# A change to a kernel

A Trainium2 kernel in raw Bass. Each change is traced through the code before it is run; then its result is given, and at the end why.

## The inputs

From the reference program:

~~~python
D_MODEL = 1024
BATCH = 1
SEQ = 512
DEPTH = 2
N_A_LAYERS = DEPTH // 2
N_B_LAYERS = DEPTH - N_A_LAYERS
HEAD_DIM = 64
EPS = 1e-6
ROPE_THETA = 10000.0
MLSTM_HEADS = 4
MLSTM_DV = (3 * D_MODEL // 4) // MLSTM_HEADS
MLSTM_DQK = MLSTM_DV // 2
MLSTM_QK_W = MLSTM_HEADS * MLSTM_DQK
MLSTM_V_W = MLSTM_HEADS * MLSTM_DV
MLSTM_CHUNK = 64
GATE_SOFTCAP = 15.0
M_INIT = -1e30
SWA_Q_HEADS = (3 * D_MODEL // 4) // HEAD_DIM
SWA_KV_HEADS = 4
SWA_Q_W = SWA_Q_HEADS * HEAD_DIM
SWA_KV_W = SWA_KV_HEADS * HEAD_DIM
SWA_WINDOW = 128
MEM_TOKENS = 256
MEM_HEADS = 4
MEM_HEAD_DIM = (D_MODEL // 4) // MEM_HEADS
MEM_W = MEM_HEADS * MEM_HEAD_DIM
A_IN_W = 2 * MLSTM_QK_W + 2 * MLSTM_V_W + 2 * MLSTM_HEADS + MEM_W
B_IN_W = SWA_Q_W + MEM_W
MIX_W = MLSTM_V_W + MEM_W
D_FF = ((8 * D_MODEL // 3 + 255) // 256) * 256
CHUNK = 64
Q_BLOCK = 128
N_MIXERS = 2
HEAD_DIM_2 = 128
N_MEM = 256
MEM_WIDTH = MEM_HEADS * HEAD_DIM_2
MIX_WIDTH = 2 * D_MODEL
CONV_WIDTH = MIX_WIDTH - MEM_WIDTH
def setup_inputs(seed=0):
    out = dict(first_inputs(seed))
    for name, value in second_inputs(seed + 1).items():
        if name != "x":
            out[name + "_2"] = value
    return out
def setup_inputs(seed=0):
    import zlib
    import numpy as np
    out = dict(_drawn_inputs(seed))
    spreads = {}
    factors = {'sinks_b': 6.921,
     'mem_ln_g_2': 7.032,
     'mem_ln_b_2': 8.0,
     'a_conv_b_2': 8.0,
     'a_ln_g_2': 6.067,
     'a_ln_b_2': 8.0,
     'a_post_b_2': 3.908,
     'b_w_mkv_2': 4.938,
     'b_post_b_2': 5.681}
    for name, (base, spread) in spreads.items():
        noise = np.random.default_rng([zlib.crc32(name.encode()), seed]).standard_normal(out[name].shape)
        drawn = base * np.exp(spread * noise) if base else spread * noise
        out[name] = __import__('jax').numpy.asarray(drawn.astype(out[name].dtype))
    for name, factor in factors.items():
        out[name] = (out[name] * factor).astype(out[name].dtype)
    return out
~~~

## The kernel

This version passes the check below. Parts that the changes do not touch are left out, as marked.

~~~python
import math
import numpy as np
import concourse.bass as bass
from concourse import mybir
F32 = mybir.dt.float32
F32R = mybir.dt.float32r
I32 = mybir.dt.int32
ALU = mybir.AluOpType
AF = mybir.ActivationFunctionType
AX = mybir.AxisListType
P = 128
D = 1024
KB = D // P
SEQ = 512
NT = SEQ // P
MEMT = 2
MEM = MEMT * P
# ... lines 18 to 21 left out
LH, LQK, LV = 4, 96, 192
A_IN = 2 * LH * LQK + 2 * LH * LV + 2 * LH + 256
A_CHUNK = A_IN // 6
# ... lines 25 to 29 left out
SH, SKV, HD = 12, 4, 64
DFF = 2816
FB = DFF // P
CONVW, TAPS = 1536, 31
CB = CONVW // P
AH = 12
# ... lines 36 to 39 left out
GC_MEM, GC_LNG, GC_LNB = (0, 8), 16, 24
# ... lines 41 to 53 left out
K_ID, K_ONE = 0, 128
K_BLOCK = 256
K_TRI, K_SWA, K_CAUS, K_INV = K_BLOCK, K_BLOCK + 128, K_BLOCK + 384, K_BLOCK + 896
K_END_1 = K_INV + 32
K_ADM, K_DIST, K_SLOPE = K_BLOCK, K_BLOCK + 512, K_BLOCK + 1024
N_CONST = K_SLOPE + AH
# ... lines 60 to 97 left out
U = {key: at for at, key in enumerate(ORDERED)}
# ... lines 99 to 109 left out
    def mark(self, *event, by=1):
        self.n += by
        if event:
            assert event not in self.table, event
            self.table[event] = self.name, self.n
        return self.sem, by
    def so_far(self):
        return self.name, self.n
# ... lines 118 to 120 left out
    def wait_ge(self, name, value):
        if value > self.covered.get(name, 0):
            self.covered[name] = value
            self.engine.wait_ge(self.tallies[name].sem, value)
# ... lines 125 to 127 left out
def staggered(count, delays):
    return [[(s, step - delays[s]) for s in reversed(range(len(delays))) if 0 <= step - delays[s] < count]
            for step in range(count + delays[-1])]
Y_ORDER = [*range(AH, MIXB), *range(AH)]
def build(nc, x_in, mem_in, mem2_in, pos_in, cols_in, rows_in, const_in, weights_in, out, known):
# ... lines 133 to 137 left out
    def after(*event):
        return known["events"][event] if known else ("loaded", 1)
# ... lines 140 to 146 left out
    T, A, V, G = tally("group_full"), tally("act_done"), tally("dve_done"), tally("pool_done")
    PE, ACT, DVE, POOL, SP = (Waits(e, tallies) for e in (pe, act, dve, pool, sp))
    mem_park = nc.dram_tensor("mem_park", (2, P, 2048), F32, kind="Internal").ap()
    at = [16512]
    def place(name, shape, dtype=F32, offset=None):
        size = 4 * int(np.prod(shape[1:]))
        if offset is None:
            offset, at[0] = at[0], at[0] + (size + 31) // 32 * 32
        return nc.alloc_sbuf_tensor_at(name, shape, dtype, offset=offset)
    const = place("const", [P, N_CONST])
# ... lines 157 to 159 left out
    small = place("small", [P, 256])
# ... lines 161 to 165 left out
    small_rows = place("small_rows", [P, 32])
    x_res = place("x_res", [P, NT, D])
    x_base = at[0]
    XH = place("XH", [P, KB, SEQ], F32R)
    XL = place("XL", [P, KB, SEQ], F32R)
# ... lines 171 to 173 left out
    big = at[0]
    BIG = (229344 - big) // 32 * 32
    assert BIG >= 2 * FB * SEQ * 4 + 4096, BIG
    S_buf = [place(f"S{j}", [P, SEQ], offset=x_base + 2048 * j) for j in range(4)]
    T_buf = [place(f"T{j}", [P, SEQ], offset=x_base + 8192 + 2048 * j) for j in range(4)]
# ... lines 179 to 192 left out
    mix_ffn = [[const[:, K_CAUS:K_CAUS + 512], place("mix_ffn0", [P, 512], offset=big + 94336)[:, :],
# ... lines 194 to 197 left out
    mem_kv1 = [place("mem_kv1_0", [P, 2, 2, 256], offset=big + 41088),
               place("mem_kv1_1", [P, 2, 2, 256], offset=big + 90240)]
    m2_parts = [place(f"m2_{part}", [P, KB, MEM], F32R, offset=o) for part, o in (("high", big + 16384), ("low", big + 77952))]
    scr2 = [place(f"scr2_{j}", [P, MEM], offset=big + 86144 + 1024 * j) for j in range(2)]
    m2_keys = place("m2_keys", [P, 1024], offset=big + 40960)
    m2_values = place("m2_values", [P, 1024], offset=big + 86144)
    mem_tok = [place("mem_tok0", [P, MEMT, D], offset=big + 57344), place("mem_tok1", [P, MEMT, D], offset=big + 77952)]
    pos = place("pos", [P, NT], I32, offset=big + 36864)
# ... lines 206 to 211 stand in the diff
    kT = place("kT", [P, 2, SEQ], offset=big + 24576)
    kT_swapped = place("kT_swapped", [P, 2, SEQ], offset=big + 28672)
    qT = place("qT", [P, KB, SEQ], offset=big + 45184)
    Y = place("Y", [P, MIXB, SEQ], offset=big)
# ... lines 216 to 244 left out
    S_dsa = [place(f"Sd{j}", [P, SEQ], offset=o) for j, o in enumerate(
        (misc + 20480, misc + 22528, misc + 24576, row_at + 6144))]
    T_dsa = [place(f"Td{j}", [P, SEQ], offset=row_at + 2048 * j) for j in range(3)]
    silu = [row_b[:, 0:512], row_b[:, 512:1024]]
    bank = [nc.alloc_psum_tensor(f"bank{b}", [P, SEQ], F32) for b in range(8)]
    ident = const[:, K_ID:K_ID + P]
# ... lines 251 to 256 stand in the diff
    def take_bank(ring, *group):
        first, count = {"product": (0, 4), "spare": (4, 4), "all": (0, 8), "beside": (0, 2), "six": (2, 6), "five": (3, 5), "third": (2, 1), "fourth": (3, 1), "jobs": (6, 2), "sums": (7, 1)}[ring]
        b = first + turn.get(ring, 0) % count
        turn[ring] = turn.get(ring, 0) + 1
        if b in held:
            PE.wait_ge(*after("emptied", *held[b]))
        held[b] = group
        banks_of[group] = b
        return bank[b]
    def bank_of(*group):
        return bank[known["banks"][group] if known else 0]
    split, lowered, lowered_pool = [0], [0], [U[A_SLOTS[2]]]
    def load_units_sp():
        for u in range(2, N_UNITS):
# ... lines 271 to 273 left out
            SP.wait_ge("split_lo", u - 1)
# ... lines 275 to 283 left out
    def split_act():
# ... lines 285 to 291 left out
        for q, (s, gain) in enumerate(blocks):
            act.activation(WH[j][:, s], RAW[j][:, s], AF.Copy, scale=gain).then_inc(
                *(hi.mark() if q == len(blocks) - 1 else A.mark("block", u, q)))
        if not blocks:
            act.activation(WH[j][:, :], RAW[j][:, :], AF.Copy).then_inc(*hi.mark())
    def lower_pool():
# ... lines 298 to 300 left out
        pool.tensor_tensor(WL[j][:, :], RAW[j][:, :], WH[j][:, :].bitcast(F32), ALU.subtract).then_inc(*lo.mark())
    def lower_dve(between=()):
# ... lines 303 to 307 left out
        for q, (s, gain) in enumerate(blocks):
            last = q == len(blocks) - 1
# ... lines 310 to 319 left out
    def split_quarter_act(q):
# ... lines 321 to 325 left out
        last = q == 3
# ... lines 327 to 329 left out
    def lower_quarter_dve(q):
        u, j = lowered[0], lowered[0] % 2
        s = slice(q * UNIT // 4, (q + 1) * UNIT // 4)
        last = q == 3
# ... lines 334 to 341 left out
        pe.matmul(ps, ah, bh, start=first, stop=False)
        pe.matmul(ps, ah, bl, start=False, stop=False)
        return pe.matmul(ps, al, bh, start=False, stop=last)
    FEATURE_STEPS = 18
    def feature_step_pe(k, u, n=SEQ, widths=(P, P), first=0, source=None, half=None,
# ... lines 347 to 351 left out
        if k == 0:
            PE.wait_ge("split_lo", u + 1)
        elif k <= 2 * KB:
# ... lines 355 to 362 left out
            if kb == KB - 1 and half != 0:
                mm.then_inc(*(used if c else T).mark("full", u, c))
# ... lines 365 to 367 left out
    def chunk_tile_pe(u, group, t, k0, n, k_blocks, tokens, per_unit=4, first=0, ring="product", last=False):
        ks, j = range(k0, min(k0 + per_unit, k_blocks)), u % 2
        if k0 == 0:
            take_bank(ring, *group, t)
        ps = bank[banks_of[(*group, t)]]
        for kb in ks:
            th, tl, k = tokens(kb)
            tt = slice(first + t * P, first + (t + 1) * P)
            s = slice((kb - k0) * n, (kb - k0 + 1) * n)
            mm = three_passes(ps[:, 0:n], th[:, k, tt], tl[:, k, tt], WH[j][:, s], WL[j][:, s],
                              kb == 0, kb == k_blocks - 1)
        if ks[-1] == k_blocks - 1:
            mm.then_inc(*(used if last else T).mark("full", *group, t))
        elif last:
            mm.then_inc(*used.mark())
    def chunk_unit_pe(u, group, k0, n, k_blocks, tiles, tokens, per_unit=4, first=0, ready=None, ring="product"):
        PE.wait_ge("split_lo", u + 1)
        if ready is not None:
            PE.wait_ge(*after(*ready, min(k0 + per_unit, k_blocks) - 1))
        for t in range(tiles):
            chunk_tile_pe(u, group, t, k0, n, k_blocks, tokens, per_unit, first, ring, t == tiles - 1)
    TAIL = [(0, 0), (1, 0), (0, 1), (1, 1), (2, 0), (3, 0), (2, 1), (3, 1)]
    def chunk_pe(u, group, n, k_blocks, tiles, tokens, per_unit=4, first=0, ready=None):
        for i, k0 in enumerate(range(0, k_blocks, per_unit)):
# ... lines 392 to 397 stand in the diff
        return Y_high, Y_low, kb
    def from_h(kb):
        return HH, HL, kb
    def chunk_out_act(group, tiles, dst, sums=None, units=1):
        for _ in range(units - 1):
            split_act()
        for t in range(tiles):
            ACT.wait_ge(*after("full", *group, t))
            ps = bank_of(*group, t)[:, 0:dst(t).shape[-1]] if known else bank[0]
            if sums is None:
                act.activation(dst(t), ps, AF.Copy).then_inc(*A.mark("emptied", *group, t))
            else:
                act.activation(dst(t), ps, AF.Copy).then_inc(*A.mark())
                ACT.wait_ge(*A.so_far())
                act.activation(ps, ps, AF.Square, scale=1.0 / 32, accum_out=sums(t)).then_inc(
# ... lines 413 to 417 left out
    def first_loads_sp():
# ... lines 419 to 423 left out
        sp.dma_start(const[:, 0:K_BLOCK], const_in[:, 0:K_BLOCK]).then_inc(*loaded_first.mark(by=16))
# ... lines 425 to 429 left out
        sp.dma_start(const[:, K_BLOCK:K_END_1], const_in[:, K_BLOCK:K_END_1]).then_inc(*loaded.mark(by=16))
        sp.dma_start(cols[:, 0:GC_MIXPRE[0]], cols_in[:, 0:GC_MIXPRE[0]]).then_inc(*loaded.mark(by=16))
        sp.dma_start(pos[:, :], pos_in).then_inc(*loaded.mark("constants", by=16))
    def first_loads_pool():
# ... lines 434 to 437 left out
        pool.dma_start(small_rows[:, 0:2 * LH + SH],
                       rows_in[R_GATE:N_ROWS].rearrange("(a n) -> a n", a=1).partition_broadcast(P)
                       ).then_inc(*pooled.mark("small_rows", by=16))
# ... lines 441 to 444 left out
    def root_pool(v, eps, name):
        pool.tensor_tensor(v, v, eps[:, 0:v.shape[-1]] if known else eps, ALU.add).then_inc(*G.mark())
# ... lines 447 to 456 left out
    def turn_tile_pe(name, src, t, ring="spare", halves=range(2)):
# ... lines 458 to 463 left out
    def parts_of_tile_act(name, t, high=None, halves=range(2)):
        high = XH if high is None else high
# ... lines 466 to 470 left out
    def parts_of_tile_dve(name, t, parts=None, halves=range(2)):
        high, low = parts or (XH, XL)
# ... lines 473 to 483 left out
    def mix_squares_act(group, c, t, mix):
        ACT.wait_ge(*after("full", *group, t))
        act.activation(mix(t), bank_of(*group, t)[:, :], AF.Square, scale=1.0 / 32,
                       accum_out=mix_squares[:, c + 2 * t:c + 2 * t + 1]).then_inc(*A.mark("mix_squared", *group, t))
# ... lines 488 to 507 left out
    def tail_pe(name, group, u, k0, k_blocks, tokens, pre):
        for t, b in TAIL:
            if t == 0:
                PE.wait_ge("split_lo", u + b + 1)
            if (t, b) == (3, 1):
                turn_normed_pe(name, 0, pre)
            chunk_tile_pe(u + b, group, t, k0 + 4 * b, 512, k_blocks, tokens, last=t == NT - 1)
        turn_normed_pe(name, 1, pre)
# ... lines 516 to 633 left out
        for kb in range(KB):
# ... lines 635 to 639 left out
        for kb in range(KB):
# ... lines 641 to 661 left out
        for layer in range(2):
# ... lines 663 to 669 left out
        for layer in range(2):
# ... lines 671 to 725 left out
        for kind, shift in ((1, 0.0), (0, 0.25)):
# ... lines 727 to 745 left out
        for kind in (1, 0):
# ... lines 747 to 909 left out
        ps = take_bank("spare", "log_sums")
# ... lines 911 to 922 left out
        act.activation(gates, gates, AF.Tanh, scale=1.0 / SOFTCAP).then_inc(*A.mark())
# ... lines 924 to 926 left out
        act.activation(nlf, e_f, AF.Ln, bias=1.0).then_inc(*A.mark("log_forget"))
# ... lines 928 to 949 left out
    FIRST_JOBS = [(kind, 4 * t + h) for t in range(NT) for kind, h in
                  (("lstm", 0), ("lstm", 1), ("lstm", 2), ("mem", 0), ("mem", 1), ("lstm", 3), ("mem", 2), ("mem", 3))]
    FIRST_PE = staggered(len(FIRST_JOBS), (0, 1, 3, 5))
# ... lines 953 to 956 left out
    def S_of(i, w, layer=0):
        return (S_buf if layer else S_lstm)[i % 4][:, 0:w]
    def T_of(i, w, layer=0):
        ring = T_buf if layer else T_lstm
        return ring[i % len(ring)][:, 0:w]
    def turned(i):
        kind, k = FIRST_JOBS[i]
        return (("turn", "lstm", k), ("lstm_out", k)) if kind == "lstm" else (("turn", "mem", 0, k), ("mem_out", 0, k))
    def last_columns_pe(t, b, q):
        u, kb = U["in_a", 2 * LAST + b], 4 * b + q
# ... lines 967 to 970 left out
        s, tt = slice(q * A_CHUNK, (q + 1) * A_CHUNK), slice(t * P, (t + 1) * P)
        mm = three_passes(bank[banks_of["in_a", LAST, t]][:, 0:A_CHUNK], XH[:, kb, tt], XL[:, kb, tt], WH[u % 2][:, s],
                          WL[u % 2][:, s], kb == 0, kb == KB - 1)
# ... lines 974 to 977 left out
    FIRST_FILL = {first + q: (what, t, b, q) for first, what, t, b in (
# ... lines 979 to 983 left out
        u, kb = U["out", 0, b], 4 * b + q
# ... lines 985 to 989 left out
        s, tt = slice(q * 512, (q + 1) * 512), slice(t * P, (t + 1) * P)
# ... lines 991 to 1045 left out
        turn_tile_pe(("mixed", 0), mixed, t, ring, [half])
    def turn_scores_pe(name, S, w, ring="all"):
        ps = take_bank(ring, "turn", *name)
        for c in range(w // P):
            mm = pe.transpose(ps[:, c * P:(c + 1) * P], S[:, c * P:(c + 1) * P], ident)
        mm.then_inc(*T.mark("full", "turn", *name))
    def turn_scores_act(name, dst, w):
        ACT.wait_ge(*after("full", "turn", *name))
        act.activation(dst, bank_of("turn", *name)[:, 0:w], AF.Copy).then_inc(*A.mark("emptied", "turn", *name))
    def mlstm_act():
        in_a_tile_act(LAST, 0)
        for n in range(max(max(TURN_STEPS), len(FIRST_ACT)) + 1):
            for stage, i in FIRST_ACT[n] if n < len(FIRST_ACT) else []:
                kind, j = FIRST_JOBS[i]
# ... lines 1060 to 1071 left out
                else:
                    ACT.wait_ge(*after("full", "lstm_out", j))
                    ACT.wait_ge(*after("lstm_recip", j))
                    act.activation(mixed[:, t, h * LV:(h + 1) * LV], bank_of("lstm_out", j)[:, 0:LV], AF.Copy,
                                   scale=stat(4, i)).then_inc(*A.mark("emptied", "lstm_out", j))
# ... lines 1077 to 1084 left out
                parts_of_tile_act(("mixed", 0), t, halves=[half])
    def mlstm_dve():
        DVE.wait_ge(*after("emptied", "qk", 2 * LH - 1))
        for n in range(max(max(TURN_STEPS) + 1, len(FIRST_DVE)) + 1):
            for stage, i in FIRST_DVE[n] if n < len(FIRST_DVE) else []:
                kind, j = FIRST_JOBS[i]
# ... lines 1091 to 1123 left out
                parts_of_tile_dve(("mixed", 0), t, halves=[half])
    MEM_JOBS = [(t, h) for t in range(NT) for h in range(4)]
    def memory_job_pe(stage, i, k, layer, qb, ring):
        t, h = MEM_JOBS[k]
        if stage == 0:
            r = slice(64 * (h % 2), 64 * (h % 2) + 64)
            ps = take_bank(ring, "mem", layer, k)
            pe.matmul(ps[:, 0:MEM], qb(h // 2)[r, t * P:(t + 1) * P], mem_kv1[layer][r, 0, h // 2, :], start=True,
                      stop=True).then_inc(*T.mark("full", "mem", layer, k))
        elif stage == 2:
            PE.wait_ge(*after("mem_recip", layer, k))
            turn_scores_pe(("mem", layer, k), S_of(i, MEM, layer), MEM, ring)
        elif stage == 3:
            PE.wait_ge(*after("emptied", "turn", "mem", layer, k))
            ps = take_bank(ring, "mem_out", layer, k)
            for c in range(MEMT):
                mm = pe.matmul(ps[:, 0:64], T_of(i, SEQ, layer)[:, c * P:(c + 1) * P],
                               mem_kv1[layer][:, 1, c, h * 64:(h + 1) * 64], start=c == 0, stop=c == MEMT - 1)
            mm.then_inc(*T.mark("full", "mem_out", layer, k))
    def memory_job_act(stage, i, k, layer, turned_before=()):
        if stage == 0:
            ACT.wait_ge(*after("mem_max", layer, k))
            if turned_before:
                ACT.wait_ge(*after("full", *turned_before))
            act.activation(S_of(i, MEM, layer), bank_of("mem", layer, k)[:, 0:MEM], AF.Exp, bias=stat(1, i), scale=HD ** -0.5,
                           accum_out=stat(2, i)).then_inc(*A.mark("emptied", "mem", layer, k))
        elif stage == 2:
            turn_scores_act(("mem", layer, k), T_of(i, MEM, layer), MEM)
    def memory_job_dve(stage, i, k, layer):
        t, h = MEM_JOBS[k]
        if stage == 0:
            DVE.wait_ge(*after("full", "mem", layer, k))
            dve.tensor_reduce(stat(0, i), bank_of("mem", layer, k)[:, 0:MEM], AX.X, ALU.max).then_inc(*V.mark())
            DVE.wait_ge(*V.so_far())
            dve.tensor_scalar(stat(1, i), stat(0, i), -HD ** -0.5, None, ALU.mult).then_inc(*V.mark("mem_max", layer, k))
        elif stage == 1:
            DVE.wait_ge(*after("emptied", "mem", layer, k))
            dve.reciprocal(stat(4, i), stat(2, i)).then_inc(*V.mark("mem_recip", layer, k))
        elif stage == 3:
            DVE.wait_ge(*after("full", "mem_out", layer, k))
            dve.tensor_scalar(mixed[:, t, 768 + h * 64:832 + h * 64], bank_of("mem_out", layer, k)[:, 0:64], stat(4, i),
                              None, ALU.mult).then_inc(*V.mark("emptied", "mem_out", layer, k))
    head_squares = small[:, 64:80]
    def head_square_act(j):
# ... lines 1168 to 1171 left out
        act.activation(squares_junk[j % 2][:, :], mixed[:, t, h * LV:(h + 1) * LV], AF.Square, scale=LV ** -0.5,
                       accum_out=head_squares[:, j:j + 1]).then_inc(*A.mark("head_squared", j))
    def head_norm_pool():
        for j in range(LH * NT):
            mean_square = head_squares[:, j:j + 1]
            POOL.wait_ge(*after("head_squared", j))
            pool.tensor_scalar(mean_square, mean_square, EPS, None, ALU.add).then_inc(*G.mark())
            POOL.wait_ge(*G.so_far())
            pool.tensor_tensor(mean_square, mean_square, minus_half[:, 0:1], ALU.pow).then_inc(*G.mark("head_root", j))
    def head_norm_dve(j):
        t, h = divmod(j, LH)
        s = slice(h * LV, (h + 1) * LV)
        DVE.wait_ge(*after("head_root", j))
        DVE.wait_ge(*after("head_factor", t))
        dve.scalar_tensor_tensor(out=mixed[:, t, s], in0=mixed[:, t, s], scalar=head_squares[:, j:j + 1],
                                 in1=proj[:, t, COL_O + h * LV:COL_O + (h + 1) * LV], op0=ALU.mult,
                                 op1=ALU.mult).then_inc(*V.mark("head_normed", j))
    def mlstm_pool():
        POOL.wait_ge(*after("m1_squares"))
        load_row_pool("b", R_MLSTM, "mlstm", LH * LV)
# ... lines 1192 to 1240 stand in the diff
            mix_scaled_dve(("out", layer, 0), 0, t, out_mix)
        lower_dve()
        tail_dve(("n1", layer), ("out", layer, 1), (out_mix, last_mix), True)
    def out_first_pool(layer):
        tail_pool(("n1", layer), True)
    def feed_forward_pe(layer):
# ... lines 1247 to 1249 left out
        chunk_pe(U["ffn_out", layer, 0], ("ffn_out", layer, 0), 512, FB, NT, from_h)
        for i in range(4):
            chunk_unit_pe(U["ffn_out", layer, 6 + i], ("ffn_out", layer, 1), 4 * i, 512, FB, NT, from_h)
        tail_pe(("n2", layer), ("ffn_out", layer, 1), U["ffn_out", layer, 10], 16, FB, from_h, False)
    def feed_forward_act(layer):
        if layer:
            ACT.wait_ge(*after("park", 1, "keys"))
        for i in range(FB):
# ... lines 1258 to 1263 left out
            act.activation(HH[:, i, :], silu[i % 2], AF.Copy).then_inc(*A.mark("hidden_high", layer, i))
# ... lines 1265 to 1272 left out
    def feed_forward_dve(layer):
        if layer:
            DVE.wait_ge(*after("park", 1, "values"))
        for i in range(FB):
# ... lines 1277 to 1279 left out
            dve.tensor_tensor(silu[i % 2], silu[i % 2], bank_of(u, 1)[:, :], ALU.mult).then_inc(*V.mark("emptied", u, 1))
            DVE.wait_ge(*after("hidden_high", layer, i))
            dve.tensor_tensor(HL[:, i, :], silu[i % 2], HH[:, i, :].bitcast(F32), ALU.subtract).then_inc(
# ... lines 1283 to 1325 left out
    def turn_all_pe(name, src, blocks, ring="spare"):
# ... lines 1327 to 1335 left out
    def in_b_act():
        for first in range(0, NT, 2):
            for t in range(first, first + 2):
                ACT.wait_ge(*after("full", "kv", t))
                ACT.wait_ge(*after("root", "x", *N2, t))
                act.activation(kv_tok[:, t, :], bank_of("kv", t)[:, :], AF.Copy, scale=x_root[:, t:t + 1]).then_inc(
                    *A.mark("emptied", "kv", t))
            split_act()
        for c in range(2):
# ... lines 1345 to 1350 left out
            for t in range(NT):
                ACT.wait_ge(*after("full", "q", c, t))
                act.activation(q_tok[:, t, 512 * c:512 * c + 512], bank_of("q", c, t)[:, :], AF.Copy,
                               scale=x_root[:, t:t + 1]).then_inc(*A.mark("emptied", "q", c, t))
# ... lines 1355 to 1372 left out
    def rotate_dve(buf, heads, group, first, name, tiles=range(NT), scratch=0):
        n = heads * 32
        for t in tiles:
            DVE.wait_ge(*after("emptied", *group, t))
            v4 = buf[:, t, first * HD:(first + heads) * HD].rearrange("p (h two f) -> p h two f", two=2, f=32)
            x1, x2 = v4[:, :, 0, :], v4[:, :, 1, :]
            cos = rotary[:, 0, t, :].rearrange("p (a f) -> p a f", a=1).to_broadcast([P, heads, 32])
            sin = rotary[:, 1, t, :].rearrange("p (a f) -> p a f", a=1).to_broadcast([P, heads, 32])
            s1 = qT[:, scratch, 0:n].rearrange("p (h f) -> p h f", f=32)
            s2 = qT[:, scratch + 1, 0:n].rearrange("p (h f) -> p h f", f=32)
            dve.tensor_tensor(s1, x1, sin, ALU.mult).then_inc(*V.mark())
            dve.tensor_tensor(s2, x2, sin, ALU.mult).then_inc(*V.mark())
            DVE.wait_ge(*V.so_far())
            dve.tensor_tensor(x1, x1, cos, ALU.mult).then_inc(*V.mark())
            dve.tensor_tensor(x2, x2, cos, ALU.mult).then_inc(*V.mark())
            DVE.wait_ge(*V.so_far())
            dve.tensor_tensor(x1, x1, s2, ALU.subtract).then_inc(*V.mark())
# ... lines 1390 to 1400 stand in the diff
    BESIDE = [(layer, unit, k) for layer in range(2) for unit in range(4)
              for k in range(FEATURE_STEPS if unit < 2 else VALUE_STEPS)]
    QUARTERS = {1 + 2 * q: q for q in range(4)}
    for e, (layer, unit, k) in enumerate(BESIDE):
# ... lines 1405 to 1414 stand in the diff
            return
        layer, unit, k = BESIDE[e]
        u = U["mem2_kv", layer, unit]
        if unit < 2:
            feature_step_pe(k, u, n=MEM, source=m2_parts, ring="beside")
        elif k % 2 == 0:
            t, q, (high, low) = k // KB, k % KB // 2, m2_parts
            kb, s = 4 * (unit - 2) + q, slice(512 * q, 512 * q + 512)
            if k == 0:
                PE.wait_ge("split_lo", u + 1)
            if kb == 0:
                take_bank("beside", "mem2_v", layer, t)
            mm = three_passes(bank[banks_of["mem2_v", layer, t]][:, :], high[:, kb, t * P:(t + 1) * P],
                              low[:, kb, t * P:(t + 1) * P], WH[u % 2][:, s], WL[u % 2][:, s], kb == 0, kb == KB - 1)
            if kb == KB - 1:
                mm.then_inc(*(used if t == MEMT - 1 else T).mark("full", "mem2_v", layer, t))
            elif (t, q) == (MEMT - 1, 3):
                mm.then_inc(*used.mark())
    def beside_act(e):
# ... lines 1434 to 1437 left out
        layer, unit, k = BESIDE[e]
        u = U["mem2_kv", layer, unit]
        if unit < 2 and k in (KB, FEATURE_STEPS - 1):
# ... lines 1441 to 1444 left out
            act.activation(m2_keys[:, MEM * (2 * unit + c):MEM * (2 * unit + c + 1)], bank_of(u, c)[:, 0:MEM],
                           AF.Copy).then_inc(*A.mark("emptied", u, c))
        elif unit == 3 and k % KB == KB - 1:
# ... lines 1448 to 1451 left out
            act.activation(m2_values[:, 512 * t:512 * t + 512], bank_of("mem2_v", layer, t)[:, :], AF.Copy).then_inc(
# ... lines 1453 to 1457 left out
        for layer in range(2):
# ... lines 1459 to 1462 left out
    def sliding_pe():
        for t in range(NT):
            PE.wait_ge(*after("emptied", "q", 1, t))
        turn_all_pe("qT", q_tok, EARLY_BLOCKS[4:])
# ... lines 1467 to 1500 stand in the diff
            return
        t, h = SWA[i - 16]
        g, w = h // 3, band(t)
        r = slice(64 * (h % 2), 64 * (h % 2) + 64)
        keys = kT if h % 2 == g % 2 else kT_swapped
        if (t, h) == (0, 2 * LATE_BLOCKS[0]):
            PE.wait_ge(*after("emptied", "qT", LATE_BLOCKS[-1]))
# ... lines 1508 to 1562 stand in the diff
        memory2_pool()
        park_pool()
    JOB_DELAYS = (1, 3, 4, 5)
    def job_steps(count):
        steps = []
        for step in range(count + 6):
            now = [(s, step - 1 - d) for s, d in ((3, 5), (2, 4), (1, 3), (0, 1)) if 0 <= step - 1 - d < count]
            query = 0 <= step < count
            steps += [now] + ([] if len(now) == 4 and query else [[]])
        return steps
    ATT_SCALE = P ** -0.5
    def second_memory_job(layer, t, h, S_ring, T_ring, i):
        kv = kv2[layer]
        return dict(query=Y[:, AH + h, t * P:(t + 1) * P], keys=kv[:, h * MEM:(h + 1) * MEM], width=MEM,
                    value=lambda c: kv[:, 1024 + 512 * c + h * P:1024 + 512 * c + (h + 1) * P], S=S_ring[i % len(S_ring)],
                    T=T_ring[i % len(T_ring)], out=Y[:, AH + h, t * P:(t + 1) * P], bias=None, rings=(len(S_ring), len(T_ring)))
    def job_pe(stage, name, i, job, ring="spare"):
        w = job["width"]
        if stage == 0:
            ps = take_bank(ring, name, i)
            pe.matmul(ps[:, 0:w], job["query"], job["keys"], start=True, stop=True).then_inc(*T.mark("full", name, i))
        elif stage == 2:
# ... lines 1585 to 1588 left out
            mm.then_inc(*T.mark("full", "turn", name, i))
        elif stage == 3:
            PE.wait_ge(*after("emptied", "turn", name, i))
# ... lines 1592 to 1595 left out
            mm.then_inc(*T.mark("full", "out", name, i))
    def job_act(stage, name, i, job):
        w = job["width"]
        S = job["S"][:, 0:w]
        if stage == 0:
            ACT.wait_ge(*after("job_max", name, i))
            if job["bias"] is None:
                if i >= job["rings"][0]:
                    ACT.wait_ge(*after("full", "turn", name, i - job["rings"][0]))
                act.activation(S, bank_of(name, i)[:, 0:w], AF.Exp, bias=stat(1, i), scale=ATT_SCALE,
                               accum_out=stat(2, i)).then_inc(*A.mark("emptied", name, i))
            else:
                act.activation(S, S, AF.Exp, bias=stat(1, i), accum_out=stat(2, i)).then_inc(*A.mark("exp", name, i))
        elif stage == 1 and name == "mem_a":
            ACT.wait_ge(*after("reciprocal", name, i))
# ... lines 1611 to 1620 left out
    def job_dve(stage, name, i, job):
        w = job["width"]
        S = job["S"][:, 0:w]
# ... lines 1624 to 1632 left out
            dve.tensor_scalar(stat(1, i), stat(0, i), -ATT_SCALE if job["bias"] is None else -1.0, None, ALU.mult).then_inc(
                *V.mark("job_max", name, i))
# ... lines 1635 to 1645 left out
            dve.scalar_tensor_tensor(out=job["S"][:, 0:job["width"]], in0=dist, scalar=slope, in1=chosen, op0=ALU.mult,
                                     op1=ALU.add).then_inc(*V.mark("bias", name, i))
# ... lines 1648 to 1670 left out
    def back_tail_pe(name, tokens, ring, between=()):
# ... lines 1672 to 1833 left out
        for step, now in enumerate(staggered(CB, (0, 2, 3))):
# ... lines 1835 to 1856 left out
        dve.tensor_tensor(conv_in[c][:, PAD:PAD + SEQ], glu_buffer(c), bank_of(u, 0)[:, :], ALU.mult).then_inc(*V.mark("emptied", u, 0))
    def tap_dve(c, k):
        so_far, source = bank[4 + c % 2][:, :], conv_in[c][:, k:k + SEQ]
# ... lines 1860 to 1866 left out
        out, event = (Y[:, c, :], ("convolved", c)) if k == TAPS - 1 else (so_far, ("tap", c, k))
# ... lines 1868 to 1913 left out
        for step, now in enumerate(staggered(CB, (0, 2, 3))):
# ... lines 1915 to 1988 left out
        ps = take_bank("spare", "wi")
# ... lines 1990 to 1993 left out
        ps = take_bank("spare", "values")
# ... lines 1995 to 2070 left out
        steps = FEATURE_STEPS * len(select_units(t))
# ... lines 2072 to 2079 left out
        for event in (("emptied", "values"), ("emptied", "wi"), ("ki_twice",)):
# ... lines 2081 to 2117 left out
    def sparse_jobs():
        jobs = []
        for i in range(4):
            for g in range(3):
                h = 3 * i + g
                for t in range(NT):
                    w, n = (t + 1) * P, 16 * i + 5 * g + t
                    jobs.append(dict(head=h, query=Y[:, h, t * P:(t + 1) * P], keys=dkT[:, 0:w], width=w, value=lambda c: d_val[:, c, :],
                                     S=S_dsa[n % 4], T=T_dsa[n % 3], out=Y[:, h, t * P:(t + 1) * P], rings=(4, 3),
                                     bias=(const[:, K_DIST + 512 - w:K_DIST + 512], const[:, K_SLOPE + h:K_SLOPE + h + 1],
# ... lines 2128 to 2131 left out
    B_JOBS = job_steps(64)
# ... lines 2133 to 2135 left out
    def gate_steps(lag):
        at = {}
        for h in range(AH):
            last = 16 * (h // 3) + 5 * (h % 3) + NT - 1
            step = next(n for n, now in enumerate(B_JOBS) if (3, last) in now) + lag
# ... lines 2141 to 2146 left out
        for event in (("sel", NT - 1), ("kv2", 1), ("emptied", U["b_mem_q", 1], 1)):
# ... lines 2148 to 2218 left out
        for step in staggered(len(GATED_LATE), (0, 1)):
# ... lines 2220 to 2247 left out
    def program_pe():
        in_a_pe()
        mlstm_pe()
        out_first_pe(0)
# ... lines 2252 to 2258 stand in the diff
        select_pe()
        gate_b_pe()
        last_pe()
    def program_act():
# ... lines 2263 to 2337 left out
    for layer in range(2):
        feature_blocks([("mem_kv", layer, 0)], a["w_mem_kv"][layer], run(0, 2))
        token_chunks([("mem_kv", layer, 1)], a["w_mem_kv"][layer][:, 256:], 256, per_unit=8)
    for layer, w in enumerate((a["a_w_mkv_2"][0], a["b_w_mkv_2"][0])):
# ... lines 2342 to 2347 left out
    for layer in range(2):
# ... lines 2349 to 2399 left out
~~~

## The check

Each version is built for the chip and then run in the instruction-level simulator with its race detector on. The run must end, and the outputs must be finite and agree with the reference within bounds. A version can fail by a data race, a semaphore race, a deadlock, NaN or inf, wrong values, a read of memory that it has not written, or a refusal by the build. The simulator fills memory that was never written with NaN and refuses most reads of bytes that still belong to an earlier tile.

## Change 1, to the kernel above

~~~diff
--- before.py
+++ after.py
@@ -206,6 +206,7 @@
     qkT = place("qkT", [P, 2 * LH, SEQ], offset=big + 45184)
     mixed = place("mixed", [P, NT, D], offset=big + 61568)
     m1_parts = [place(f"m1_{part}", [P, KB, MEM], F32R, offset=big + o) for part, o in (("high", 65536), ("low", 73728))]
+    mixed_high = place("mixed_high", [P, KB, SEQ], F32R, offset=big + 61568)
     mqT = place("mqT", [P, 2, SEQ], offset=big + 77952)
     q_tok = place("q_tok", [P, NT, D], offset=big)
     kv_tok = place("kv_tok", [P, NT, 2 * SKV * HD], offset=big + 32768)
@@ -251,6 +252,8 @@
     ones = const[:, K_ONE:K_ONE + P]
     def col(base, k):
         return cols[:, base + k:base + k + 1]
+    def stat_pair(kind, p):
+        return small[:, 16 + 8 * kind + 2 * (p % 4):18 + 8 * kind + 2 * (p % 4)]
     def stat(kind, i):
         return small[:, 16 + 8 * kind + i % 8:17 + 8 * kind + i % 8]
     turn, held = {}, {}
@@ -392,6 +395,8 @@
             chunk_unit_pe(u + i, group, k0, n, k_blocks, tiles, tokens, per_unit, first, ready)
     def from_x(kb):
         return XH, XL, kb
+    def from_mixed(kb):
+        return mixed_high, XL, kb
     def from_y(kb):
         return Y_high, Y_low, Y_ORDER[kb]
     def from_blocks(kb):
@@ -1192,49 +1197,33 @@
         POOL.wait_ge(*after("m1_squared"))
         load_row_pool("a", R_MIXPOST[0], "mix_post0")
         head_norm_pool()
-    def turn_mixed_pe(layer, ready):
-        for event in ready:
-            PE.wait_ge(*after(*event))
-        for kb in range(KB):
-            ps = take_bank("spare", "mixed", layer, kb)
+    LATE_TILE = [(0, 1), (1, 1), (3, 0), (2, 1), (3, 1)]
+    def out_tile_pe(t, b):
+        if t == 0:
+            PE.wait_ge("split_lo", U["out", 1, b] + 1)
+        PE.wait_ge(*after("emptied", "slide_out", last_pair(t)))
+        chunk_tile_pe(U["out", 1, b], ("out", 1, 0), t, 4 * b, 512, KB, from_mixed,
+                      ring=("beside", "beside", "third", "fourth")[t], last=t == NT - 1)
+    def out_first_pe(layer):
+        if layer:
+            out_tile_pe(3, 0)
             for t in range(NT):
-                mm = pe.transpose(ps[:, t * P:(t + 1) * P], mixed[:, t, kb * P:(kb + 1) * P], ident)
-            mm.then_inc(*T.mark("full", "mixed", layer, kb))
-    def turn_mixed_act(layer):
-        for kb in range(KB):
-            ACT.wait_ge(*after("full", "mixed", layer, kb))
-            act.activation(XH[:, kb, :], bank_of("mixed", layer, kb)[:, :], AF.Copy).then_inc(*A.mark("high", "mixed", layer, kb))
-    def turn_mixed_dve(layer):
-        for kb in range(KB):
-            DVE.wait_ge(*after("high", "mixed", layer, kb))
-            dve.scalar_tensor_tensor(out=XL[:, kb, :], in0=bank_of("mixed", layer, kb)[:, :], scalar=1.0,
-                                     in1=XH[:, kb, :].bitcast(F32), op0=ALU.mult, op1=ALU.subtract).then_inc(
-                *V.mark("emptied", "mixed", layer, kb))
-    LATE_TILE = [(0, 1), (1, 1), (3, 0), (2, 1), (3, 1)]
-    def out_first_pe(layer, ready=()):
-        if layer:
-            turn_mixed_pe(layer, ready)
-            PE.wait_ge(*after("emptied", "mixed", layer, KB - 1))
-            chunk_pe(U["out", layer, 0], ("out", layer, 0), 512, KB, NT, from_x)
+                out_tile_pe(t, 1)
         else:
             PE.wait_ge("split_lo", U["out", 0, 1] + 1)
             for t, b in LATE_TILE:
                 PE.wait_ge(*after("emptied", "mixed", 0, t, 1))
                 chunk_tile_pe(U["out", 0, b], ("out", 0, 0), t, 4 * b, 512, KB, from_x, ring="fourth",
                               last=t == NT - 1)
-        tail_pe(("n1", layer), ("out", layer, 1), U["out", layer, 2], 0, KB, from_x, True)
+        tail_pe(("n1", layer), ("out", layer, 1), U["out", layer, 2], 0, KB, from_mixed if layer else from_x, True)
         head_pe(("n1", layer), U["ffn_in", layer, 0], True)
     def out_first_act(layer):
-        if layer:
-            turn_mixed_act(layer)
         split_act()
         for t in range(NT):
             mix_squares_act(("out", layer, 0), 0, t, out_mix)
         split_act()
         tail_act(("n1", layer), ("out", layer, 1), True)
     def out_first_dve(layer):
-        if layer:
-            turn_mixed_dve(layer)
         lower_dve()
         DVE.wait_ge(*after("row", f"mix_post{layer}"))
         for t in range(NT):
@@ -1390,11 +1379,10 @@
             dve.tensor_tensor(x2, x2, s1, ALU.add).then_inc(*(V.mark("rotated", name) if t == NT - 1 else V.mark()))
             DVE.wait_ge(*V.so_far())
     SWA = [(t, h) for t in range(NT) for h in range(SH)]
-    SLIDE_ORDER = staggered(16 + len(SWA), (0, 2, 3, 5))
-    EARLY_BLOCKS, LATE_BLOCKS, LATE_STEP = (0, 1, 2, 3, 6, 7), (4, 5), 15
-    SLIDE_PE = [[(stage, i) for stage, i in step if stage or i % 2 == 0] for step in SLIDE_ORDER]
-    def slide_name(i):
-        return ("mem", 1, i) if i < 16 else ("swa", i - 16)
+    PAIRS = 8 + len(SWA) // 2
+    TURN_LAG, VALUE_LAG, PART_LAG = 2, 3, 4
+    SLIDE_STEPS = PAIRS + PART_LAG
+    EARLY_BLOCKS, LATE_BLOCKS, LATE_STEP = (0, 1, 2, 3, 6, 7), (4, 5), 8
     def band(t):
         return P if t == 0 else 2 * P
     VALUE_STEPS = 2 * KB
@@ -1405,10 +1393,10 @@
         if k == (FEATURE_STEPS if unit < 2 else VALUE_STEPS) - 1:
             for q in range(4):
                 QUARTERS[e + 1 + 2 * q] = q
-    BESIDE_LAGS = 2, 3
+    BESIDE_LAGS = 1, 2
     BESIDE_ENTRIES = max(QUARTERS) + 1
     def beside(n, lag=0):
-        steps, n = len(SLIDE_ORDER) - BESIDE_LAGS[1], n - lag
+        steps, n = PAIRS + 1, n - lag
         return range(BESIDE_ENTRIES * n // steps, BESIDE_ENTRIES * (n + 1) // steps) if 0 <= n < steps else []
     def beside_pe(e):
         if e >= len(BESIDE):
@@ -1467,34 +1455,58 @@
         PE.wait_ge(*after("emptied", "qT", EARLY_BLOCKS[-1]))
         PE.wait_ge(*after("swapped", 1, 1))
         PE.wait_ge(*after("low", "m2", KB - 1))
-        for n, step in enumerate(SLIDE_PE):
+        for n in range(SLIDE_STEPS):
             if n == LATE_STEP:
                 PE.wait_ge(*after("rotated", ("q", 1)))
                 turn_all_pe("qT", q_tok, LATE_BLOCKS, "six")
+            step = [(stage, n - lag) for stage, lag in ((2, VALUE_LAG), (1, TURN_LAG), (0, 0)) if 0 <= n - lag < PAIRS]
             other = beside(n)
             for stream, k in woven(len(step), len(other)):
                 if stream == 1:
                     beside_pe(other[k])
                     continue
-                stage, i = step[k]
+                stage, p = step[k]
                 if stage == 0:
-                    slide_scores_pe(i)
-                    slide_scores_pe(i + 1)
-                elif i < 16:
-                    memory_job_pe(stage, i, i, 1, None, "six")
-                elif stage == 2:
-                    PE.wait_ge(*after("swa_recip", i - 16))
-                    turn_scores_pe(("swa", i - 16), S_of(i, SEQ, 1), band(SWA[i - 16][0]), "six")
-                elif stage == 3:
-                    t, h = SWA[i - 16]
-                    PE.wait_ge(*after("emptied", "turn", "swa", i - 16))
-                    ps = take_bank("six", "swa_out", i - 16)
-                    n_keys = band(t) // P
-                    for c in range(n_keys):
-                        mm = pe.matmul(ps[:, 0:HD], T_of(i, SEQ, 1)[:, c * P:(c + 1) * P],
-                                       kv_tok[:, t - n_keys + 1 + c, 256 + h // 3 * HD:256 + (h // 3 + 1) * HD],
-                                       start=c == 0, stop=c == n_keys - 1)
-                    mm.then_inc(*T.mark("full", "swa_out", i - 16))
+                    slide_scores_pe(2 * p)
+                    slide_scores_pe(2 * p + 1)
+                elif stage == 1:
+                    slide_turn_pe(p)
+                else:
+                    slide_values_pe(p)
+            if n >= PAIRS and n < PAIRS + 3:
+                out_tile_pe(n - PAIRS, 0)
+    def slide_width(p):
+        return MEM if p < 8 else band(SWA[2 * p - 16][0])
+    def slide_scores_of(i):
+        w = slide_width(i // 2)
+        return S_buf[i // 2 % 4][:, w * (i % 2):w * (i % 2) + w]
+    def slide_value(i, c):
+        if i < 16:
+            h = MEM_JOBS[i][1]
+            return mem_kv1[1][:, 1, c, h * HD:(h + 1) * HD]
+        t, h = SWA[i - 16]
+        return kv_tok[:, t - band(t) // P + 1 + c, 256 + h // 3 * HD:256 + (h // 3 + 1) * HD]
+    def pair_place(p):
+        t, h = MEM_JOBS[2 * p] if p < 8 else SWA[2 * p - 16]
+        return (6 if p < 8 else 0) + h // 2, slice(t * P, (t + 1) * P)
+    def last_pair(t):
+        return 8 + SH // 2 * (t + 1) - 1
+    def slide_turn_pe(p):
+        PE.wait_ge(*after("slide_scaled", p))
+        ps = take_bank("six", "slide_turn", p)
+        for c in range(2 * slide_width(p) // P):
+            mm = pe.transpose(ps[:, c * P:(c + 1) * P], S_buf[p % 4][:, c * P:(c + 1) * P], ident)
+        mm.then_inc(*T.mark("full", "slide_turn", p))
+    def slide_values_pe(p):
+        PE.wait_ge(*after("emptied", "slide_turn", p))
+        ps = take_bank("six", "slide_out", p)
+        n = slide_width(p) // P
+        for c in range(n):
+            for i in range(2):
+                mm = pe.matmul(ps[HD * i:HD * i + HD, 0:P], slide_value(2 * p + i, c),
+                               T_buf[p % 4][:, (n * i + c) * P:(n * i + c + 1) * P], start=c == 0, stop=c == n - 1)
+                if c == n - 1:
+                    mm.then_inc(*(T.mark("full", "slide_out", p) if i else T.mark()))
     def slide_scores_pe(i):
         if i < 16:
             memory_job_pe(0, i, i, 1, lambda c: qT[:, 6 + c, :], "six")
@@ -1508,55 +1520,91 @@
         ps = take_bank("six", "swa", i - 16)
         pe.matmul(ps[:, 0:w], qT[r, h // 2, t * P:(t + 1) * P], keys[r, g // 2, (t + 1) * P - w:(t + 1) * P],
                   start=True, stop=True).then_inc(*T.mark("full", "swa", i - 16))
+    def slide_turn_act(p):
+        w = 2 * slide_width(p)
+        ACT.wait_ge(*after("full", "slide_turn", p))
+        act.activation(T_buf[p % 4][:, 0:w], bank_of("slide_turn", p)[:, 0:w], AF.Copy).then_inc(
+            *A.mark("emptied", "slide_turn", p))
+    def slide_high_act(p):
+        kb, tt = pair_place(p)
+        ACT.wait_ge(*after("full", "slide_out", p))
+        act.activation(mixed_high[:, kb, tt], bank_of("slide_out", p)[:, 0:P], AF.Copy).then_inc(
+            *A.mark("high", "slide_out", p))
+    def slide_exp_act(p):
+        ACT.wait_ge(*after("slide_max", p))
+        if p < 8 and p >= 4:
+            ACT.wait_ge(*after("full", "slide_turn", p - 4))
+        for i in range(2 * p, 2 * p + 2):
+            S = slide_scores_of(i)
+            if p < 8:
+                act.activation(S, bank_of("mem", 1, i)[:, 0:MEM], AF.Exp, bias=stat(1, i), scale=HD ** -0.5,
+                               accum_out=stat(2, i)).then_inc(*A.mark("emptied", "mem", 1, i))
+            else:
+                act.activation(S, S, AF.Exp, bias=stat(1, i), accum_out=stat(2, i)).then_inc(*A.mark())
+        if p >= 8:
+            act.activation(stat_pair(3, p), stat_pair(3, p), AF.Exp).then_inc(*A.mark("slide_exp", p))
     def sliding_act():
         turn_all_act("qT", EARLY_BLOCKS[4:], qT)
-        for n, step in enumerate(SLIDE_ORDER):
+        for n in range(SLIDE_STEPS + BESIDE_LAGS[1]):
             if n == LATE_STEP:
                 turn_all_act("qT", LATE_BLOCKS, qT)
-            for stage, i in step:
-                if i < 16:
-                    memory_job_act(stage, i, i, 1, ("turn", *slide_name(i - 4)) if i >= 4 else ())
-                    continue
-                t, h = SWA[i - 16]
-                w = band(t)
-                if stage == 0:
-                    ACT.wait_ge(*after("swa_max", i - 16))
-                    act.activation(S_of(i, w, 1), S_of(i, w, 1), AF.Exp, bias=stat(1, i), accum_out=stat(2, i)).then_inc(*A.mark())
-                    act.activation(stat(3, i), small_rows[:, 8 + h:9 + h], AF.Exp, bias=stat(1, i)).then_inc(
-                        *A.mark("swa_exp", i - 16))
-                elif stage == 2:
-                    turn_scores_act(("swa", i - 16), T_of(i, w, 1), w)
+            if 0 <= n - PART_LAG < PAIRS:
+                slide_high_act(n - PART_LAG)
+            if 0 <= n - TURN_LAG < PAIRS:
+                slide_turn_act(n - TURN_LAG)
+            if n < PAIRS:
+                slide_exp_act(n)
             for other in beside(n, BESIDE_LAGS[0]):
                 beside_act(other)
+    def slide_max_dve(p):
+        for i in range(2 * p, 2 * p + 2):
+            if p < 8:
+                DVE.wait_ge(*after("full", "mem", 1, i))
+                dve.tensor_reduce(stat(0, i), bank_of("mem", 1, i)[:, 0:MEM], AX.X, ALU.max).then_inc(*V.mark())
+                continue
+            t, h = SWA[i - 16]
+            w = band(t)
+            DVE.wait_ge(*after("full", "swa", i - 16))
+            DVE.wait_ge(*after("full", "slide_turn", p - 4))
+            dve.tensor_tensor_reduce(slide_scores_of(i), bank_of("swa", i - 16)[:, 0:w], const[:, K_SWA + 256 - w:K_SWA + 256],
+                                     HD ** -0.5, small_rows[:, 8 + h:9 + h], ALU.add, ALU.max,
+                                     stat(0, i)).then_inc(*V.mark("emptied", "swa", i - 16))
+        DVE.wait_ge(*V.so_far())
+        dve.tensor_scalar(stat_pair(1, p), stat_pair(0, p), -HD ** -0.5 if p < 8 else -1.0, None, ALU.mult).then_inc(
+            *(V.mark("slide_max", p) if p < 8 else V.mark()))
+        if p >= 8:
+            h = SWA[2 * p - 16][1]
+            dve.tensor_tensor(stat_pair(3, p), small_rows[:, 8 + h:10 + h], stat_pair(0, p), ALU.subtract).then_inc(
+                *V.mark("slide_max", p))
+    def slide_scaled_dve(p):
+        if p < 8:
+            DVE.wait_ge(*after("emptied", "mem", 1, 2 * p + 1))
+        else:
+            DVE.wait_ge(*after("slide_exp", p))
+            dve.tensor_tensor(stat_pair(2, p), stat_pair(2, p), stat_pair(3, p), ALU.add).then_inc(*V.mark())
+            DVE.wait_ge(*V.so_far())
+        dve.reciprocal(stat_pair(4, p), stat_pair(2, p)).then_inc(*V.mark())
+        DVE.wait_ge(*V.so_far())
+        for i in range(2 * p, 2 * p + 2):
+            S = slide_scores_of(i)
+            dve.tensor_scalar(S, S, stat(4, i), None, ALU.mult).then_inc(*(V.mark("slide_scaled", p) if i % 2 else V.mark()))
+    def slide_low_dve(p):
+        kb, tt = pair_place(p)
+        DVE.wait_ge(*after("high", "slide_out", p))
+        dve.tensor_tensor(XL[:, kb, tt], bank_of("slide_out", p)[:, 0:P], mixed_high[:, kb, tt].bitcast(F32),
+                          ALU.subtract).then_inc(*V.mark("emptied", "slide_out", p))
     def sliding_dve():
-        for n, step in enumerate(SLIDE_ORDER):
-            for stage, i in step:
-                if i < 16:
-                    memory_job_dve(stage, i, i, 1)
-                    continue
-                t, h = SWA[i - 16]
-                w = band(t)
-                if stage == 0:
-                    DVE.wait_ge(*after("full", "swa", i - 16))
-                    DVE.wait_ge(*after("full", "turn", *slide_name(i - 4)))
-                    dve.tensor_tensor_reduce(S_of(i, w, 1), bank_of("swa", i - 16)[:, 0:w], const[:, K_SWA + 256 - w:K_SWA + 256],
-                                             HD ** -0.5, small_rows[:, 8 + h:9 + h], ALU.add, ALU.max,
-                                             stat(0, i)).then_inc(*V.mark("emptied", "swa", i - 16))
-                    DVE.wait_ge(*V.so_far())
-                    dve.tensor_scalar(stat(1, i), stat(0, i), -1.0, None, ALU.mult).then_inc(*V.mark("swa_max", i - 16))
-                elif stage == 1:
-                    DVE.wait_ge(*after("swa_exp", i - 16))
-                    dve.tensor_tensor(stat(2, i), stat(2, i), stat(3, i), ALU.add).then_inc(*V.mark())
-                    DVE.wait_ge(*V.so_far())
-                    dve.reciprocal(stat(4, i), stat(2, i)).then_inc(*V.mark("swa_recip", i - 16))
-                elif stage == 3:
-                    DVE.wait_ge(*after("full", "swa_out", i - 16))
-                    dve.tensor_scalar(mixed[:, t, h * HD:(h + 1) * HD], bank_of("swa_out", i - 16)[:, 0:HD], stat(4, i), None,
-                                      ALU.mult).then_inc(*V.mark("emptied", "swa_out", i - 16))
+        for n in range(SLIDE_STEPS + BESIDE_LAGS[1]):
+            if 0 <= n - PART_LAG < PAIRS:
+                slide_low_dve(n - PART_LAG)
+            if 0 <= n - 1 < PAIRS:
+                slide_scaled_dve(n - 1)
+            if n < PAIRS:
+                slide_max_dve(n)
             for other in beside(n, BESIDE_LAGS[1]):
                 beside_dve(other)
-            if n % 3 == 2 and n < 12:
-                rotate_dve(q_tok, SH - KB, ("q", 1), KB, ("q", 1), range(n // 3, n // 3 + 1), LATE_BLOCKS[0])
+            if 1 <= n <= NT:
+                rotate_dve(q_tok, SH - KB, ("q", 1), KB, ("q", 1), range(n - 1, n), LATE_BLOCKS[0])
     def sliding_pool():
         POOL.wait_ge(*after("emptied", "ffn_out", 0, 1, NT - 1))
         load_row_pool("a", R_MIXPOST[1], "mix_post1")
@@ -2252,7 +2300,7 @@
         feed_forward_pe(0)
         in_b_pe()
         sliding_pe()
-        out_first_pe(1, [("emptied", "swa_out", 47)])
+        out_first_pe(1)
         feed_forward_pe(1)
         conv_pe()
         index_pe()
~~~

### Trace

1. Hunks in order.
 - `mixed_high`, F32R, at big+61568.
 - `stat_pair` over `small`; `from_mixed`.
 - `out_first_*` loses the turning of `mixed`; `out_tile_pe` takes rings beside/beside/third/fourth.
 - The slide schedule becomes 32 pairs, with lags 2, 3, 4 and beside lags 1, 2.
 - PE, ACT and DVE sliding bodies are rewritten with `slide_turn`, `slide_out`, `slide_max`, `slide_exp`, `slide_scaled`.
 - `rotate_dve` moves to steps 1..4, and the call of `out_first_pe(1)` changes.

2. Addresses. `mixed_high` is 8·512·4 = 16384 bytes, big+61568..77952, exactly `mixed`. `qT` ends at 61568 and `m2_parts` low starts at 77952. `S_buf` and `T_buf` cover `XH`, while `XL` lies apart. The low parts therefore go to `XL` and the high parts cannot use `XH`, which matches `from_mixed`.

3. Stats. `stat(kind, 2p)` is column 16+8·kind+(2p mod 8), and `stat_pair` starts at 2·(p mod 4): equal. For p=8, h=0, `small_rows[:, 8:10]` gives sinks 0 and 1. For p=31, h=10, it gives 18:20. The values agree.

4. Shape of the products. For p=8, w=128: S halves are 0:128 and 128:256, there are two transposes, n=1, and T chunks are 0 and 1. For p=31, w=256: four transposes, and T chunk index is 2i+c. The value matmul gives value.T @ T, [64,128], at partitions 64i. With h = 2·kb+i this is feature block h//2, and memory heads go to block 6+h//2. It equals the transposed `mixed`.

5. Written bits. Does the interleaved order c0i0, c0i1, c1i0, c1i1 lose a partial sum? The Trainium skill's PSUM page says `first_mm` clears the bank only on the quadrants written. Half 0 writes quadrants 0-1 and half 1 writes 2-3, so neither start clears the other. Output at partition 64 is a legal column tile.

6. Softmax ordering for p≥8. DVE writes S after `after("full", "slide_turn", p - 4)`, waits `V.so_far()`, then forms -max and sink-max. ACT waits `slide_max`, runs the exps and the exp of the sinks, and marks `slide_exp`. DVE waits it, adds, waits, takes the reciprocal, waits, scales, and marks `slide_scaled`. For p<8 ACT writes S; it waits the turn of p-4, and DVE waits `emptied mem 2p+1`. Reuse of stats four pairs later is behind those same waits, since `slide_scaled_dve(p-4)` precedes `slide_max_dve(p)` on DVE.

7. `T_buf[p%4]` was read by `slide_values_pe(p-4)` at PE step p-1. ACT overwrites it after `full slide_turn p`, issued at PE step p+2. Matmuls complete in program order by the TensorE page, so this is ordered.

8. Ring "six" in steady state takes out(n-3), turn(n-2), score, score. Six takes back these hold score A(n-2), score B(n-2), out(n-4), turn(n-3). out(n-4) is emptied by DVE as its first work of step n, after ACT's first work of step n, which needs only PE step n-1. No cycle. At n=8 the late blocks come first. If each takes one bank, they reuse mem 12 and 13, emptied in ACT step 6; the body of `turn_all_pe` is left out. out 5 then reuses out 4's bank: ACT step 8 first empties the late blocks, whose transposes are already issued, then does high 4. Closed.

9. Late rotation. DVE rotates tiles 0..3 in steps 1..4 with scratch `qT` blocks 4 and 5. PE reads the rotated tokens at step 8, and the first scores on block 4 are pair 12. Closed.

10. Beside stream: 143 entries over 33 steps, first entries 0,4,8,13,17,... Unit starts are 0,18,36,52,68,86,104,120. Could PE wait on a lowering that DVE does too late? Unit 4's last quarter is entry 58, step 13, lowered at DVE step 15; unit 4 starts at entry 68, also step 15. DVE step 15 first needs PE's scores 15. Entry 68 is the fourth of 65..68 and scores is the third of three stages. An even interleaving puts the scores first or ties; `woven` is left out. Unit 7 is alike: entry 110 is lowered at DVE step 27, start 120 is the last entry of step 27. Other units have a spare step: for unit 5, DVE 19 against PE 20. A cycle needs an uneven `woven`; nothing printed shows one. `woven(0, 0)` at n=35 rests on the same line.

11. Output tiles. Entries 120..126 prepare out unit 0, lowered by DVE step 31; PE uses it at step 32, after its beside entries. Entries 136..142 prepare unit 1, by DVE step 34; it is used after the loop. Those entries fit the two splits that remain in `out_first_act` for units 2 and 3. `used` is marked by `last` at t=3 for both units.

12. Banks of the open tiles. t=0 and 1 take banks 0 and 1 at steps 32 and 33, when the last beside entry is issued. Twelve beside takes leave the parity even, and `mem2_v` is emptied by ACT steps 30 and 32. t=2 takes bank 2 at step 34, after pair 31's values; step 35 takes nothing. t=3 takes bank 3 after the loop. Later takes wait for `emptied`. The removed takes are four on "product" and eight on "spare", so those rotations keep their phase.

13. Reads of the parts. `last_pair(t)` = 13, 19, 25, 31, and `emptied slide_out` follows both the high and the low write. Memory pairs are earlier on both engines. The first write of `XL` follows a PE product issued after in_b's matmuls, so old readers are done.

14. Lifetime. `mixed_high` now lives to the end of the tail. `HL` covers it, but its writes follow ffn products on PE, after the tail. Where `out_mix` lies is left out; no printed placement in 61568..77952 is written in that phase.

15. `mixed_high` is read as F32R written by ACT, and `XL` as F32R written by DVE, with one PSUM input. Legal.

16. The riskiest new access is the read of `mixed_high` and `XL` by output tiles while later pairs still write other columns; `PE.wait_ge(*after("emptied", "slide_out", last_pair(t)))` closes it. What remains is the tight step-15 and step-27 coupling, plus left-out names and placements. The forecast is a pass, with deadlock the main alternative.

Verdict before the run: it passes the check (chance of passing: 82 in 100).

### Result

The version passed the check. It also gave the right result on a Trainium2 chip.

## Why change 1 passed

A near version deadlocked:

~~~text
DeadlockException: Deadlock detected!
simulate(): machine quiescent with 62 timeline(s) still parked — deadlock:
  core 0 I-11772: parked on SemWait { wait: SyncWait { sync_type: semaphore, id: 121, ant_name: Some("dve_done"), wait_mode: sem_ge_imm, wait_value: Some(725), wait_reg: None }, receive_overhead_ns: 8 }
  core 0 I-15075: parked on SemWait { wait: SyncWait { sync_type: semaphore, id: 119, ant_name: Some("group_full"), wait_mode: sem_ge_imm, wait_value: Some(241), wait_reg: None }, receive_overhead_ns: 7 }
[cut]
~~~

From that version to this one:

~~~diff
--- before.py
+++ after.py
@@ -1596,10 +1596,10 @@
     def sliding_dve():
         for n in range(SLIDE_STEPS + BESIDE_LAGS[1]):
+            if 0 <= n - PART_LAG < PAIRS:
+                slide_low_dve(n - PART_LAG)
             if 0 <= n - 1 < PAIRS:
                 slide_scaled_dve(n - 1)
             if n < PAIRS:
                 slide_max_dve(n)
-            if 0 <= n - PART_LAG < PAIRS:
-                slide_low_dve(n - PART_LAG)
             for other in beside(n, BESIDE_LAGS[1]):
                 beside_dve(other)
~~~

The most fragile place is ring "six", which has six banks. A steady step of `sliding_pe` makes four takes: values of pair n-3, turn of pair n-2, then two score tiles of pair n. Six takes before the first score tile lies `slide_out` of pair n-4, so `take_bank` makes PE wait for its `emptied` mark. That mark comes from `slide_low_dve(n - PART_LAG)`, on DVE's step n. `slide_max_dve(n)` on the same queue waits for those scores.

This version calls `slide_low_dve` first. It needs only `high`, which ACT gives early in step n from values issued in PE step n-1. The bank is therefore freed before DVE waits for the scores.

The near version called it after `slide_max_dve(n)`. PE then waits for DVE's later instruction, while DVE waits for PE's blocked scores. By count this first closes at n=4: the score tile for memory job 8 needs `slide_out` 0 emptied, and `slide_low_dve(0)` stands behind `slide_max_dve(4)`. The message shows parked waits on `dve_done` 725 and `group_full` 241, though it names neither engine. The only differing lines are that call's position.

The deciding rule comes from the code: a wait must not stand ahead, on its own queue, of the instruction that lets it be met.

The trace in hindsight. The forecast was right, and step 8 decided it: it recounted the ring, found out(n-4) under the score tile, and closed it with "emptied by DVE as its first work of step n". The near version moves exactly that work and deadlocks.

Recounted: 143 entries over 33 steps, last pairs 13, 19, 25 and 31, and twelve beside takes.

Steps 8, 10, 11 and 14 rest partly on left-out lines: the body of `turn_all_pe`, `woven`, the splits and lowerings of the beside stream, and the places of `HL` and `out_mix`. The pass settles the step-15 and step-27 coupling for this program; the chip run separately gave the right result.

To carry over. When a software pipeline on shared PSUM banks is regrouped, count the takes back to each reused bank. Then check that the engine that empties it does so before its own wait on the product that needs the bank.
